# A change to a kernel

A Trainium2 kernel in raw Bass. Each change is traced through the code before it is run; then its result is given, and at the end why.

## The inputs

From the reference program:

~~~python
D_MODEL = 1024
BATCH = 1
SEQ = 1024
DEPTH = 1
CHUNK = 64
Q_BLOCK = 128
EPS = 1e-6
A_HEADS = 8
A_HEAD_DIM = 64
A_Q_LORA = 256
A_KV_LORA = 256
IDX_HEADS = 8
IDX_DIM = 64
IDX_TOPK_MAX = 256
ATTN_SCALE = A_HEAD_DIM ** -0.5
IDX_SCALE = (IDX_HEADS * IDX_DIM) ** -0.5
B_HEADS = 4
B_HEAD_DIM = 128
B_QK = B_HEADS * B_HEAD_DIM
CONV_WIDTH = 4
REL_BUCKETS = 32
REL_MAX_DIST = 128
MEM_LEN = 256
X_HEADS = 4
X_HEAD_DIM = 128
P_HEADS = 8
N_KEYS = 128
N_EXPERTS = N_KEYS * N_KEYS
P_TOPK = 16
P_QDIM = 256
P_TOKEN_BLOCK = 128
COL_WIDTHS = (A_Q_LORA, A_KV_LORA, IDX_DIM, IDX_HEADS, B_QK, B_QK, B_QK, B_QK, B_HEADS, B_HEADS)
IN_COLS = sum(COL_WIDTHS)
MIX_WIDTH = A_HEADS * A_HEAD_DIM + B_HEADS * B_HEAD_DIM
kernel_name = 'hybrid_dsa_gdn_peer_block'
~~~

The reference program's inputs, by name, type and shape:

~~~text
x: float32 [1, 1024, 1024]
mem: float32 [1, 256, 1024]
g_mix: float32 [1, 1024]
w_in: float32 [1, 1024, 2640]
g_cq: float32 [1, 256]
g_ckv: float32 [1, 256]
g_kidx: float32 [1, 64]
w_uq: float32 [1, 256, 8, 64]
w_iq: float32 [1, 256, 8, 64]
w_uk: float32 [1, 256, 8, 64]
w_uv: float32 [1, 256, 8, 64]
rel_bias: float32 [32, 8]
conv_w: float32 [1, 4, 1536]
A_log: float32 [1, 4]
dt_bias: float32 [1, 4]
g_onorm: float32 [1, 128]
w_out: float32 [1, 1024, 1024]
g_cross: float32 [1, 1024]
g_mem: float32 [1, 1024]
wq_x: float32 [1, 1024, 4, 128]
wk_x: float32 [1, 1024, 4, 128]
wv_x: float32 [1, 1024, 4, 128]
wo_x: float32 [1, 4, 128, 1024]
g_ffn: float32 [1, 1024]
w_pq: float32 [1, 1024, 8, 256]
sub_keys: float32 [1, 8, 2, 128, 128]
u_emb: float32 [1, 16384, 1024]
v_emb: float32 [1, 16384, 1024]
g_final: float32 [1024]
~~~

## The kernel

This version passes the check below. Parts that the changes do not touch are left out, as marked.

~~~python
from contextlib import ExitStack, contextmanager
import math
import numpy as np
import concourse.bass as bass
from concourse import mybir
P = 128
D_MODEL, SEQ = 1024, 1024
NT = SEQ // P
DK = D_MODEL // P
CHUNK = 64
EPS = 1e-6
A_HEADS, A_DIM, A_LORA = 8, 64, 256
IDX_HEADS, IDX_DIM, TOPK = 8, 64, 256
B_HEADS, B_DIM = 4, 128
B_QK = B_HEADS * B_DIM
# ... lines 16 to 30 left out
MASKED = -1e30
# ... lines 32 to 38 left out
AX = mybir.AxisListType
# ... lines 40 to 48 left out
    def then(self, ins):
        self.n += 1
        ins.then_inc(self.sem, 1)
        self.eng.wait_ge(self.sem, self.base + self.n)
def bcast(ap, axis, n):
    shape = list(ap.shape)
    shape.insert(axis, n)
    return ap.unsqueeze(axis).to_broadcast(shape)
def wait(eng, sem, value):
    if not isinstance(value, int) or value > 0:
        eng.wait_ge(sem, value)
# ... lines 60 to 64 left out
        last = pe.matmul(out, lhsT=ll, rhs=rh, start=False, stop=(k == chunks - 1))
# ... lines 66 to 73 left out
def norm_transposed(nc, name, src, dram, gain, ident, outT, tiles, outL=None):
    with ExitStack() as ctx:
        sb = lambda n, sh: ctx.enter_context(nc.sbuf_tensor(f"{name}_{n}", sh, F32))
        ps = ctx.enter_context(nc.psum_tensor(f"{name}_ps", [P, 4, 512], F32))
# ... lines 78 to 93 left out
        def _(act):
            for t in range(tiles):
# ... lines 96 to 99 left out
                act.activation(junk[:, t % 2, :], src[:, t, :], ACT.Square, accum_out=ssq[:, t:t + 1]).then_inc(s["squared"], 1)
# ... lines 101 to 103 left out
            for b in range(0 if outL else 1, groups * DK, 1 if outL else 2):
                k, g = b // groups, b % groups
                act.wait_ge(s["transposed"], b + 1)
                act.activation(outT[:, k, g * per * P:(g + 1) * per * P], ps[:, b % 4, 0:per * P], ACT.Copy, scale=gain[:, k:k + 1]).then_inc(s["evac_s"], 1)
# ... lines 108 to 139 left out
def project(nc, a, hT, hL, lat, ident):
# ... lines 141 to 143 left out
    with ExitStack() as ctx:
# ... lines 145 to 150 left out
        square = sb("pj_square", [P, NT, P])
# ... lines 152 to 161 left out
        def _(sp):
            sp.dma_start(cw[:, :, :], a["conv_w"]).then_inc(s["cw_loaded"], 16)
            for c in range(chunks):
                wait(sp, s["wc_low"], c)
                sp.dma_start(wc[:, :, :], w_in[:, :, COL_QKV + c * P:COL_QKV + (c + 1) * P]).then_inc(s["wc_loaded"], 16)
            for i, (col, to, width) in enumerate(pieces):
                wait(sp, s["wt_low"], i - 1)
# ... lines 169 to 175 left out
        def _(pool):
            for c in range(chunks):
                pool.wait_ge(s["stage_ready"], c + 1)
                pool.dma_start(a["nat"][:, :, c * P:(c + 1) * P].rearrange("t p n -> p t n"), stage[:, c % 2]).then_inc(s[f"stored{c % 2}"], 16)
# ... lines 180 to 222 left out
        def _(act):
            def chunk_high(c):
                act.wait_ge(s["wc_loaded"], 16 * (c + 1))
                wait(act, s["chunk_done"], c - 1)
                act.activation(wch[:, c % 2], wc[:, :, :], ACT.Copy).then_inc(s["wc_high"], 1)
            def square_out(c):
                act.wait_ge(s["nat_done"], c + 1)
                wait(act, s["summed"], c)
                act.activation(square[:, :, :], pst[:, c % 2, :].rearrange("p (t n) -> p t n", t=NT), ACT.Square).then_inc(s["squared"], 1)
# ... lines 232 to 234 left out
            def piece_high(i):
                width = pieces[i][2]
                act.wait_ge(s[f"wt_loaded{i % 2}"], 32 * (i // 2 + 1))
                wait(act, s["tok_done"], (i - 1) * NT)
                act.activation(wth[i % 2][:, :, 0:width], wt[:, i % 2, :, 0:width], ACT.Copy).then_inc(s["wt_high"], 1)
            chunk_high(0)
            for c in range(chunks):
# ... lines 242 to 248 left out
                act.activation(raw[:, c % 2, CONV - 1:], psn[:, 2 * (c % 2):2 * (c % 2) + 2, :].rearrange("p a n -> p (a n)"), ACT.Copy).then_inc(s["raw_ready"], 1)
# ... lines 250 to 256 left out
            for i, (col, to, width) in enumerate(pieces):
                if i + 1 < len(pieces):
                    piece_high(i + 1)
                for t in range(NT):
                    act.wait_ge(s["tok_done"], n + 1)
                    if to is not None:
                        act.activation(lat[:, t, to:to + width], psn[:, n % 4, 0:width], ACT.Copy).then_inc(s["tok_evac"], 1)
# ... lines 264 to 270 left out
        def _(dve):
# ... lines 272 to 278 left out
            def stage_out(c):
                src = pst[:, c % 2, :].rearrange("p (t n) -> p t n", t=NT)
                if c < normed:
                    dve.wait_ge(s["squared"], c + 1)
                    dve.tensor_reduce(ssq[:, :], square[:, :, :], AX.X, ALU.add).then_inc(s["summed"], 1)
# ... lines 284 to 291 left out
                if c < normed:
                    dve.tensor_tensor(stage[:, c % 2], src, bcast(rinv[:, :], 2, P), ALU.mult).then_inc(s["stage_ready"], 1)
# ... lines 294 to 315 left out
def delta_gates(nc, a, lat, beta, g, eg, etail, dch, beg, tri):
    H = B_HEADS
    with ExitStack() as ctx:
# ... lines 319 to 321 left out
        ps = ctx.enter_context(nc.psum_tensor("dg_ps", [P, 128], F32))
# ... lines 323 to 329 left out
        def _(act):
            act.activation(beta[:, :, :], lat[:, :, N_B:N_B + H], ACT.Sigmoid).then_inc(s["beta_ready"], 1)
# ... lines 332 to 350 left out
        def _(dve):
            row = lambda r: bcast(r[:, :], 1, NT)
            dve.wait_ge(s["rows_loaded"], 32)
            dve.tensor_tensor(gate[:, :, :], lat[:, :, N_A:N_A + H], row(dtb), ALU.add).then_inc(s["dt_added"], 1)
            dve.wait_ge(s["negexp_done"], 1)
            dve.tensor_scalar(soft[:, :, :], soft[:, :, :], 1.0, None, ALU.add).then_inc(s["plus_one_done"], 1)
            dve.wait_ge(s["log_done"], 1)
            dve.scalar_tensor_tensor(soft[:, :, :], gate[:, :, :], 0.0, soft[:, :, :], ALU.max, ALU.add).then_inc(s["soft_ready"], 1)
# ... lines 359 to 368 left out
            dve.tensor_tensor(beg[:, :, :], beta[:, :, :], eg[:, :, :], ALU.mult).then_inc(s["done"], 1)
def shape_constants():
    i = np.arange(P)
    same = (i[:, None] // CHUNK) == (i[None, :] // CHUNK)
    j_le_i = i[:, None] <= i[None, :]
    even = np.repeat((i < CHUNK)[:, None], P, 1)
    tri = np.stack([same & j_le_i, same, even, ~even], 1)
    lower = same & (i[:, None] >= i[None, :])
    lev = [(i[:, None] // (2 * b) == i[None, :] // (2 * b)) & (i[:, None] // b % 2 == 1) & (i[None, :] // b % 2 == 0) for b in (1, 2, 4, 8, 16, 32)]
    rel = np.arange(NREL) - (NEAR - 1)
    half, exact = REL_BUCKETS // 2, REL_BUCKETS // 4
    n = np.abs(rel)
    large = exact + (np.log(np.maximum(n, exact).astype(np.float32) / np.float32(exact)) / np.float32(math.log(REL_MAX_DIST / exact)) * np.float32(half - exact)).astype(np.int32)
    bucket = np.where(rel > 0, half, 0) + np.where(n < exact, n, np.minimum(large, half - 1))
    b = np.arange(REL_BUCKETS)[:, None]
    relhot = (b == bucket[None, :]).astype(np.float32) - (b == half - 1).astype(np.float32)
# ... lines 385 to 391 stand in the diff
    }
def sparse_prepare(nc, a, proj, gains, consts, idx_keys, keys_hl, v, widx, near):
    with ExitStack() as ctx:
        sb = lambda n, sh, dt=F32: ctx.enter_context(nc.sbuf_tensor(n, sh, dt))
        w = {n: sb(f"sp_{n}", [P, 2, 512]) for n in ("w_iq", "w_uq", "w_uk", "w_uv")}
# ... lines 397 to 437 left out
        def _(act):
            n = 0
            for g, (col, width) in enumerate(((0, A_LORA), (A_LORA, A_LORA), (N_IDX, IDX_DIM))):
                for t in range(NT):
                    if n >= 2:
                        act.wait_ge(s["squared"], n - 1)
                    act.activation(junk[:, n % 2, 0:width], proj[:, t, col:col + width], ACT.Square, accum_out=ssq[:, g, t:t + 1]).then_inc(s["squared"], 1)
# ... lines 445 to 449 left out
            for i, (j, half) in enumerate(banks):
                act.wait_ge(s["transposed"], i + 1)
                out = latT[:, j] if j < 4 else idxT
                act.activation(out[:, half * 512:(half + 1) * 512], pt[i % 8][:, :], ACT.Copy, scale=gains[:, j:j + 1]).then_inc(s["lat_ready"], 1)
            act.wait_ge(s["lat_ready"], len(banks))
            act.activation(idx_high[:, :], idxT[:, :], ACT.Copy).then_inc(s["idx_high_ready"], 1)
            act.activation(idx_keys[0:IDX_DIM, :], idxT[0:IDX_DIM, :], ACT.Copy)
            for i, (name, src, dst, scale, m, half) in enumerate(heads):
# ... lines 458 to 460 left out
                act.activation(parts[:, i % 4, 0, :], pt[i % 8][:, :], ACT.Copy, scale=scale).then_inc(s["high_ready"], 1)
        @block.tensor
        def _(pe):
            pe.wait_ge(s["relb_loaded"], 16)
            pe.matmul(pt[7][0:A_HEADS, 0:NREL], lhsT=relb[:, :], rhs=consts["relhot"], start=True, stop=True).then_inc(s["bias_mm"], 1)
# ... lines 466 to 491 left out
            for j in range(4):
                i = len(heads) + NT + j
                pe.wait_ge(s["evac"], i - 7)
                pe.matmul(pt[i % 8][:, :], lhsT=consts["flip"], rhs=shifted[:, 2 * j:2 * j + 2, :].rearrange("p h c -> p (h c)"), start=True, stop=True).then_inc(s["proj_mm"], 1)
        @block.vector
        def _(dve):
# ... lines 498 to 504 left out
            for g in range(2):
                dve.tensor_tensor(proj[:, :, g * A_LORA:(g + 1) * A_LORA], proj[:, :, g * A_LORA:(g + 1) * A_LORA], bcast(rinv[:, g], 2, A_LORA), ALU.mult).then_inc(s["normed"], 1)
            for twice in range(2):
                last = dve.tensor_tensor(keys[:, :, twice, :], proj[:, :, N_IDX:N_IDX + IDX_DIM], bcast(rinv[:, 2], 2, IDX_DIM), ALU.mult)
# ... lines 509 to 517 left out
                dve.tensor_copy(v[:, t, :], pt[i % 8][:, :]).then_inc(s["evac"], 1)
            for j in range(4):
                i = len(heads) + NT + j
                dve.wait_ge(s["proj_mm"], i + 1)
                dve.tensor_copy(near[:, 2 * j:2 * j + 2, :].rearrange("p h c -> p (h c)"), pt[i % 8][:, :]).then_inc(s["evac"], 1)
def mixers(nc, a, heads, gatings, lat, mix, consts):
# ... lines 524 to 530 stand in the diff
    HEAD_FILL, INDEX_FILL = 2, 2
    with ExitStack() as ctx:
        sb = lambda n, sh, dt=F32: ctx.enter_context(nc.sbuf_tensor(n, sh, dt))
        flat = lat[:, :, :].rearrange("p t c -> p (t c)")
        tile4 = lambda at: flat[:, at:at + W4].rearrange("p (h n) -> p h n", h=B)
        score = [flat[:, 0:SEQ], sb("mx_score", [P, SEQ])[:, :]]
        logit = [flat[:, SEQ:2 * SEQ], flat[:, 2 * SEQ:3 * SEQ], sb("mx_logit", [P, SEQ])[:, :]]
        dstr, intra, mT = (tile4(3 * SEQ + i * W4) for i in range(3))
# ... lines 539 to 543 left out
        nat, zs = sb("mx_nat", [P, 2, 3 * B, P]), sb("mx_zs", [P, 2, B, P])
        square = sb("mx_square", [P, B, P])
        gon = sb("mx_gon", [P, P])
        oss, orinv, power = sb("mx_oss", [P, B]), sb("mx_orinv", [P, B]), sb("mx_power", [P, B])
        state = sb("mx_state", [P, 2, B, P])
# ... lines 549 to 555 stand in the diff
        psO = ps[:, 7, :]
        psY, psX = (ps[:, 2, 0:256], ps[:, 1, 0:256]), (ps[:, 4, :], ps[:, 3, :])
        pq, pk, pd, pg, pc, px, po = (ps[:, i, :].rearrange("p (h n) -> p h n", h=B) for i in range(7))
# ... lines 559 to 565 stand in the diff
        uses, nidx, nhead = [], 0, 0
        for b in range(NT):
            if FIRST <= b + 1 < NT:
                for h in range(H):
                    uses.append((b + 1, "index", h, nidx))
# ... lines 571 to 576 left out
        def _(sp):
# ... lines 578 to 586 left out
            def load_delta(t):
                wait(sp, s["nat_free"], t - 1)
                sp.dma_start(nat[:, t % 2].rearrange("p h n -> p (h n)"), a["nat"][t]).then_inc(s[f"nat{t % 2}"], 16)
                sp.dma_start(zs[:, t % 2].rearrange("p h n -> p (h n)"), a["silu_z"][t]).then_inc(s[f"zs{t % 2}"], 16)
# ... lines 591 to 604 left out
        def _(pe):
# ... lines 606 to 620 left out
            def transpose_probs(n):
                b, h = divmod(n, H)
                pe.wait_ge(s["exp_done"], n + 1)
                wait(pe, s["prob_ready"], n)
                for j in range(b + 1):
                    last = pe.transpose(psT[:, j * P:(j + 1) * P], logit[n % 3][:, j * P:(j + 1) * P], ident)
                last.then_inc(s["prob_mm"], 1)
            def weigh_values(n):
                b, h = divmod(n, H)
                pe.wait_ge(s["prob_ready"], n + 1)
                if h == 0:
                    wait(pe, s["out_done"], b)
                for j in range(b + 1):
                    last = pe.matmul(psO[:, h * A_DIM:(h + 1) * A_DIM], lhsT=probT[:, n % 2, j, :], rhs=v[:, j, h * A_DIM:(h + 1) * A_DIM], start=(j == 0), stop=(j == b))
# ... lines 635 to 640 stand in the diff
                    pe.transpose(pk[:, h], nat[:, t % 2, B + h, :], ident)
                for h in range(B):
                    last = pe.transpose(pd[:, h], qd[:, h, :], ident)
                last.then_inc(s["transposed"], 1)
                pe.wait_ge(s["diag_ready"], t + 1)
                pe.matmul(ps[:, 3, :], lhsT=consts["ones"], rhs=diag[:, :, :].rearrange("p h n -> p (h n)"), start=True, stop=True).then_inc(s["row_mm"], 1)
                pe.wait_ge(s["qT_ready"], t + 1)
                for h in range(B):
                    pe.matmul(pc[:, h], lhsT=kT_[:, h, :], rhs=kT_[:, h, :], start=True, stop=True)
                for h in range(B):
                    last = pe.matmul(px[:, h], lhsT=qT_[:, h, :], rhs=kT_[:, h, :], start=True, stop=True)
                last.then_inc(s["kk_mm"], 1)
                pe.wait_ge(s["m_ready"], t + 1)
                for h in range(B):
                    pe.transpose(pq[:, h], m[:, h, :], ident)
                for h in range(B):
                    last = pe.transpose(pk[:, h], intra[:, h, :], ident)
                last.then_inc(s["mT_mm"], 1)
                pe.wait_ge(s["qdT_ready"], t + 1)
                pe.wait_ge(s["intraT_ready"], t + 1)
                for l in range(5):
                    pe.wait_ge(s["c_ready"], t * 5 + l + 1)
                    for pair in range(2):
                        pe.wait_ge(s["inv_ready"], t * 11 + (2 * l + pair if l else 1))
                        for h in range(2):
                            last = pe.matmul(psY[pair][:, h * P:(h + 1) * P], lhsT=cT[:, 2 * pair + h, :], rhs=inv[:, pair, 1, h, :], start=True, stop=True)
                        last.then_inc(s["y_mm"], 1)
                    for pair in range(2):
                        pe.wait_ge(s["y_ready"], t * 10 + 2 * l + pair + 1)
# ... lines 670 to 674 left out
                        last.then_inc(s["x_mm"], 1)
                pe.wait_ge(s["inv_ready"], t * 11 + 11)
                pe.wait_ge(s["side_ready"], t + 1)
                for h in range(B):
                    pe.matmul(px[:, h], lhsT=kbg[:, h, :], rhs=inv[:, h // 2, 0, h % 2, :], start=True, stop=True)
                for h in range(B):
                    last = pe.matmul(pc[:, h], lhsT=inv[:, h // 2, 0, h % 2, :], rhs=vb[:, h, :], start=True, stop=True)
                last.then_inc(s["uw_mm"], 1)
                pe.wait_ge(s["wT_ready"], t + 1)
                for c in range(2):
                    r = slice(c * CHUNK, (c + 1) * CHUNK)
                    pe.wait_ge(s["state_ready"], 2 * t + c + 1)
                    for h in range(B):
                        last = pe.matmul(pd[r, h], lhsT=wT[:, h, r], rhs=state[:, c, h, :], start=True, stop=True)
                    last.then_inc(s["vp_mm"], 1)
                    pe.wait_ge(s["vnew_ready"], 2 * t + c + 1)
                    for h in range(B):
                        last = pe.matmul(pq[:, h], lhsT=ktail[r, h, :], rhs=vnew[r, h, :], start=True, stop=True)
                    last.then_inc(s["kv_mm"], 1)
# ... lines 694 to 696 left out
                    last.then_inc(s["o_mm"], 1)
            for b in range(NT):
                if b >= FIRST:
# ... lines 700 to 704 left out
                    pe.wait_ge(s["state_ready"], 2 * DELTAS[b][-1] + 3)
# ... lines 706 to 719 left out
        def _(act):
            def probs_out(n):
                b = n // H
                act.wait_ge(s["prob_mm"], n + 1)
                wait(act, s["out_mm"], n - 1)
                act.activation(probT[:, n % 2, 0:b + 1, :].rearrange("p j q -> p (j q)"), psT[:, 0:(b + 1) * P], ACT.Copy).then_inc(s["prob_ready"], 1)
            def delta(t):
                act.wait_ge(s["transposed"], t + 1)
                act.activation(kT_[:, :, :], pk, ACT.Copy)
                act.activation(qT_[:, :, :], pq, ACT.Copy).then_inc(s["qT_ready"], 1)
                act.wait_ge(s["dexp_ready"], t + 1)
                act.activation(decay[:, :, :], decay[:, :, :], ACT.Exp).then_inc(s["decay_ready"], 1)
                act.activation(qdT[:, :, :], pd, ACT.Copy).then_inc(s["qdT_ready"], 1)
                act.wait_ge(s["mT_mm"], t + 1)
                act.activation(intraT[:, :, :], pk, ACT.Copy).then_inc(s["intraT_ready"], 1)
                for i in range(10):
                    pair = i % 2
                    act.wait_ge(s["y_mm"], t * 10 + i + 1)
# ... lines 738 to 743 stand in the diff
                    delta(t)
                if FIRST <= b + 1 < NT:
                    for h in range(H):
                        i, n = taken[b + 1, "index", h]
                        act.wait_ge(s["dots_mm"], i + 1)
# ... lines 749 to 753 left out
                for h in range(H):
                    n = b * H + h
                    act.wait_ge(s["max_ready"], n + 1)
                    act.activation(logit[n % 3][:, 0:W], logit[n % 3][:, 0:W], ACT.Exp, bias=nmax[:, b % 2, h:h + 1], accum_out=rsum[:, b % 2, h:h + 1]).then_inc(s["exp_done"], 1)
                    if h >= 1:
                        probs_out(n - 1)
                probs_out(n)
        @block.gpsimd
        def _(pool):
# ... lines 763 to 768 stand in the diff
                pool.tensor_tensor(vb[:, :, :], nat[:, t % 2, 2 * B:], wide(beta, t), ALU.mult)
                pool.tensor_tensor(kbg[:, :, :], nat[:, t % 2, B:2 * B], wide(beg, t), ALU.mult)
                wait(pool, s["o_mm"], 2 * t)
# ... lines 772 to 777 stand in the diff
        @block.vector
        def _(dve):
            order = Order(dve, s["vorder"])
            idents = bcast(ident, 1, B)
            def top_rounds(b):
                keys = score[b % 2][:, 0:(b + 1) * P]
# ... lines 784 to 787 left out
                    order.then(dve.match_replace(keys, top8[:, :], keys, TAKEN))
                    yield
                order.then(dve.tensor_scalar(keys, keys, -1e38, MASKED, ALU.is_gt, ALU.mult))
            def outputs(b):
                dve.wait_ge(s["out_mm"], H * (b + 1))
# ... lines 793 to 810 stand in the diff
                dve.wait_ge(s["m_ready"], t + 1)
                pairs = lambda z: z.rearrange("p (a b) n -> p a b n", a=2)
                order.then(dve.tensor_tensor(inv[:, :, 1], pairs(m[:, :, :]), pairs(bcast(lev, 1, B)), ALU.mult))
                order.then(dve.tensor_tensor(inv[:, :, 1], pairs(idents), inv[:, :, 1], ALU.subtract))
                fill()
                dve.wait_ge(s["mT_mm"], t + 1)
                order.then(dve.tensor_copy(mT, pq))
                dve.tensor_tensor(cT[:, :, :], mT, bcast(levT[:, 1, :], 1, B), ALU.mult).then_inc(s["c_ready"], 1)
                order.then(dve.tensor_tensor(inv[:, :, 0], pairs(mT), pairs(bcast(levT[:, 0, :], 1, B)), ALU.mult))
                dve.tensor_tensor(inv[:, :, 0], pairs(idents), inv[:, :, 0], ALU.subtract).then_inc(s["inv_ready"], 1)
                dve.wait_ge(s["inv_ready"], t * 11 + 1)
                for l in range(5):
                    if l < 4:
                        dve.wait_ge(s["y_mm"], t * 10 + 2 * l + 2)
                        dve.tensor_tensor(cT[:, :, :], mT, bcast(levT[:, l + 2, :], 1, B), ALU.mult).then_inc(s["c_ready"], 1)
                    fill()
                    for pair in range(2):
                        dve.wait_ge(s["x_mm"], t * 10 + 2 * l + pair + 1)
                        out = inv[:, pair].rearrange("p a h n -> p (a h n)")[:, 0:512 if l < 4 else 256]
# ... lines 830 to 837 stand in the diff
                    order.then(dve.tensor_tensor(state[:, 1 - c], state[:, c], bcast(dch[:, c, t, :], 2, P), ALU.mult))
                    dve.wait_ge(s["vp_mm"], 2 * t + c + 1)
                    dve.tensor_tensor(vnew[r, :, :], u[r, :, :], pd[r], ALU.subtract).then_inc(s["vnew_ready"], 1)
                    if c == 0:
                        fill()
                    dve.wait_ge(s["kv_mm"], 2 * t + c + 1)
# ... lines 844 to 855 stand in the diff
            order.then(dve.memset(state[:, :, :, :], 0.0))
            dve.sem_inc(s["state_ready"], 1)
            def index_head(b, h):
                i, n = taken[b, "index", h]
                keys = score[b % 2][:, 0:(b + 1) * P]
# ... lines 861 to 863 left out
                else:
                    ins = dve.scalar_tensor_tensor(keys, logit[n % 3][:, 0:(b + 1) * P], widx[:, b, h:h + 1], keys, ALU.mult, ALU.add)
                ins.then_inc(s["relu_used"], 1)
                dve.wait_ge(s["relu_used"], n + 1)
            def head(b, h):
# ... lines 869 to 871 left out
                wait(dve, s["prob_mm"], n - 2)
                dve.tensor_tensor(logit[n % 3][:, 0:W], psS[:, i % 2, 0:W], score[b % 2][:, 0:W], ALU.add).then_inc(s["logit_done"], 1)
# ... lines 874 to 876 left out
                order.then(dve.tensor_tensor(tail, tail, near[:, h, NEAR - (W - lo):NEAR], ALU.add))
                dve.tensor_reduce(nmax[:, b % 2, h:h + 1], logit[n % 3][:, 0:W], AX.X, ALU.max, negate=True).then_inc(s["max_ready"], 1)
# ... lines 879 to 882 left out
            for b in range(NT):
# ... lines 884 to 892 left out
                if b < FIRST:
                    order.then(dve.memset(score[b % 2][:, 0:W], 0.0))
                    order.then(dve.memset(score[b % 2][0:CHUNK, W - CHUNK:W], MASKED))
# ... lines 896 to 900 left out
def mix_out(nc, a, mix, x, ident):
    with ExitStack() as ctx:
# ... lines 903 to 911 left out
        def _(sp):
            for k in range(DK):
                wait(sp, s["w_low"], k - 1)
# ... lines 915 to 917 left out
        def _(pe):
            def transposes(t):
                wait(pe, s["mix_low"], t - 1)
# ... lines 921 to 924 left out
            for t in range(NT):
# ... lines 926 to 928 left out
                for half in range(2):
                    n = 2 * t + half
                    cols = slice(half * 512, (half + 1) * 512)
                    wait(pe, s["y_added"], n - 3)
# ... lines 933 to 938 left out
                    last.then_inc(s["y_mm"], 1)
        @block.scalar
        def _(act):
            def mix_high(t):
                act.wait_ge(s["transposed"], t + 1)
                wait(act, s["y_mm"], 2 * (t - 1))
                act.activation(mixh[:, t % 2], pst[:, t % 2], ACT.Copy).then_inc(s["mix_high"], 1)
            mix_high(0)
            for k in range(DK):
                act.wait_ge(s[f"w_loaded{k % 2}"], 16 * (k // 2 + 1))
                act.activation(wh[:, k, :], w[:, k % 2, :], ACT.Copy).then_inc(s["w_high"], 1)
# ... lines 950 to 952 left out
        def _(dve):
# ... lines 954 to 961 left out
            for t in range(NT):
                if t + 1 < NT:
                    mix_low(t + 1)
                for half in range(2):
                    xr = x[:, t, half * 512:(half + 1) * 512]
                    dve.wait_ge(s["y_mm"], 2 * t + half + 1)
                    dve.tensor_tensor(xr, xr, psy[:, (2 * t + half) % 4, :], ALU.add).then_inc(s["y_added"], 1)
def cross_project(nc, a, hT, memT, qT, kT, v):
    with ExitStack() as ctx:
        w = {n: ctx.enter_context(nc.sbuf_tensor(f"cp_{n}", [P, DK, 512], F32)) for n in ("wk_x", "wv_x", "wq_x")}
        ps = ctx.enter_context(nc.psum_tensor("cp_ps", [P, 4, 512], F32))
# ... lines 973 to 996 left out
def cross_attend(nc, a, qT, kT, v, x, ident):
    H, SCALE = X_HEADS, X_DIM ** -0.5
    with ExitStack() as ctx:
# ... lines 1000 to 1015 left out
        def _(pe):
            def logits(t):
                wait(pe, s["exp_done"], t)
# ... lines 1019 to 1021 left out
            def output(t):
                pe.wait_ge(s["oT_ready"], t + 1)
                wait(pe, s["y_added"], t)
# ... lines 1025 to 1027 left out
                last.then_inc(s["y_mm"], 1)
            logits(0)
            pe.wait_ge(s["wo_loaded"], 16)
            for t in range(NT):
# ... lines 1032 to 1044 left out
                last.then_inc(s["o_mm"], 1)
            output(NT - 1)
        @block.scalar
        def _(act):
            def exps(t):
                act.wait_ge(s["max_ready"], t + 1)
                wait(act, s["probT_mm"], t - 1)
# ... lines 1052 to 1055 left out
            for t in range(NT):
                act.wait_ge(s["probT_mm"], t + 1)
                wait(act, s["o_mm"], t)
                act.activation(probT[:, :, :, :], psT[:, :, :, :], ACT.Copy).then_inc(s["probT_ready"], 1)
                if t + 1 < NT:
                    exps(t + 1)
                act.wait_ge(s["o_mm"], t + 1)
                act.activation(oT[:, :, :], psO[:, :, :], ACT.Copy).then_inc(s["oT_ready"], 1)
        @block.vector
        def _(dve):
            order = Order(dve, s["vorder"])
            def softmax(t):
# ... lines 1068 to 1072 left out
                dve.tensor_tensor(prob[:, t % 2], prob[:, t % 2], bcast(rinv[:, :], 2, MEM), ALU.mult).then_inc(s["prob_ready"], 1)
            def add_output(t):
                dve.wait_ge(s["y_mm"], t + 1)
                dve.tensor_tensor(x[:, t, :], x[:, t, :], psY[:, :, :].rearrange("p a n -> p (a n)"), ALU.add).then_inc(s["y_added"], 1)
# ... lines 1077 to 1083 left out
def route_scores(nc, a, hT, hL, top, topi):
    NS = 2 * P_HEADS
    with ExitStack() as ctx:
# ... lines 1087 to 1129 left out
        def _(act):
            def scores_out(i):
# ... lines 1132 to 1134 left out
                act.activation(sc[:, i % 2].rearrange("p t k -> p (t k)"), pss[:, i % 2, :], ACT.Copy).then_inc(s["s_ready"], 1)
            def weights_high(i):
# ... lines 1137 to 1139 left out
                act.activation(wh[:, i % 2], w[:, i % 2], ACT.Copy).then_inc(s["w_high"], 1)
            weights_high(0)
            for i in range(NS):
# ... lines 1143 to 1147 left out
                act.activation(qT[:, i % 2, :], psq[:, i % 2, :], ACT.Copy).then_inc(s["q_ready"], 1)
# ... lines 1149 to 1175 left out
def route_gates(nc, a, top, topi, consts):
# ... lines 1177 to 1184 left out
    ident, iota, starts = consts["ident"], consts["iota"], consts["row_starts"]
    with ExitStack() as ctx:
# ... lines 1187 to 1199 left out
        ps = ctx.enter_context(nc.psum_tensor("rg_ps", [P, 2, T, P], F32))
# ... lines 1201 to 1205 left out
        def _(dve):
# ... lines 1207 to 1213 left out
            def choose(t):
# ... lines 1215 to 1234 left out
                dve.tensor_tensor(gate, best[:, :, :], bcast(best[:, :, 0], 2, K), ALU.subtract).then_inc(s["shifted"], 1)
# ... lines 1236 to 1243 left out
                dve.tensor_tensor(col[:, :], colr[:, :], low3f[:, :], ALU.add).then_inc(s["col_ready"], 1)
                yield
                dve.tensor_tensor(hot[:, 0], bcast(posf[:, :], 2, K), bcast(starts, 1, H * K), ALU.is_ge).then_inc(s["rows_made"], 1)
# ... lines 1247 to 1257 left out
                dve.tensor_reduce(sel[:, t % 2, 0, :], hot[:, 0, :, 0:K // 2], AX.X, ALU.add).then_inc(s["sel_ready"], 1)
                dve.wait_ge(s["sel_ready"], t + 1)
            def one_hots(t):
                for m in range(UNITS):
                    dve.wait_ge(s["gate_mm"], t * UNITS + m + 1)
                    for c, hot_, ready in ((0, hot1, "hot1_made"), (1, hot2, "hot2_ready")):
                        key = routeT[:, t % 2, c, m * T:(m + 1) * T]
                        dve.tensor_tensor(hot_[:, m % SLOTS], bcast(iota, 1, T), bcast(key, 2, P), ALU.is_equal).then_inc(s[ready], 1)
# ... lines 1266 to 1275 left out
        def _(pool):
            order = Order(pool, s["porder"])
            def second_keys(t):
# ... lines 1279 to 1284 left out
                pool.tensor_tensor(hot[:, 1, :, 0:K // 2], hot[:, 1, :, 0:K // 2], hot[:, 1, :, K // 2:], ALU.add).then_inc(s["hot_weighed"], 1)
            def first_keys(t):
                pool.wait_ge(s["rows_made"], t + 1)
                order.then(pool.tensor_tensor(hot4(0), hot4(0), bcast(steps[:, t], 2, K), ALU.mult))
                pool.tensor_tensor(hot[:, 0, :, 0:K // 2], hot[:, 0, :, 0:K // 2], hot[:, 0, :, K // 2:], ALU.add).then_inc(s["rows_weighed"], 1)
# ... lines 1290 to 1320 left out
        def _(act):
# ... lines 1322 to 1324 left out
            def routes(t):
# ... lines 1326 to 1328 left out
                act.activation(routeT[:, t % 2], psR[:, t % 2, 0:3 * P].rearrange("p (a n) -> p a n", a=3), ACT.Copy).then_inc(s["route_ready"], 1)
# ... lines 1330 to 1335 left out
            def leave(t, p, m, slot):
                act.wait_ge(s["gate_mm"], m + (SLOTS + (2 * t + p) * UH + 1))
                act.activation(gates[:, p, :, bass.ds(m * T, T)], ps[:, slot].rearrange("j n i -> j i n"), ACT.Copy).then_inc(s["evac"], 1)
# ... lines 1339 to 1366 left out
def experts(nc, a, x):
# ... lines 1368 to 1370 left out
    with ExitStack() as ctx:
# ... lines 1372 to 1390 left out
        def groups_second_done(eng, n, j, back):
            wait(eng, s["y_mm"], (n - j % 2) * NY - (back - 1) * G * NY)
        @block.sync
        def _(sp):
            sp.dma_start(hh[:, :, :].bitcast(F32), a["h_high"]).then_inc(s["h_loaded"], 16)
            sp.dma_start(hl[:, :, :].bitcast(F32), a["h_low"]).then_inc(s["h_loaded"], 16)
            def loads(n, j):
                wait(sp, s["u_low"], n)
                sp.dma_start(u_sb[:, :, :], a["u_emb"][bass.ds(n, 1)].rearrange("a p k e -> p (a k) e")).then_inc(s["u_loaded"], 16)
                wait(sp, s["v_low"], n)
                sp.dma_start(v_sb[:, :], a["v_emb"][bass.ds(n, 1)].rearrange("a e d -> e (a d)")).then_inc(s["v_loaded"], 16)
                wait(sp, s["weighed"], n)
# ... lines 1403 to 1405 left out
        def _(pe):
            def first(n, j):
                pe.wait_ge(s["u_low"], n + 1)
                wait(pe, s["gelu_done"], n - 1)
# ... lines 1410 to 1413 left out
            def second(n, j):
# ... lines 1415 to 1418 left out
                for y in range(NY):
                    t, half = (q * NY + y) // 2, y % 2
                    toks, cols = slice(t * P, (t + 1) * P), slice(half * 512, (half + 1) * 512)
                    wait(pe, s["y_added"], (n - G) * NY + y - 3)
                    product(pe, psY[:, y % 4, :], lambda c: (wh[:, p, c, toks], wl[:, p, c, toks]), lambda c: (vh[:, p, c, cols], vl[:, p, c, cols]), G).then_inc(s["y_mm"], 1)
# ... lines 1424 to 1432 left out
        def _(act):
            def u_high(n, j):
                act.wait_ge(s["u_loaded"], n * 16 + 16)
                wait(act, s["act_mm"], n - 1)
                act.activation(uh[:, j % 2], u_sb[:, :, :], ACT.Copy).then_inc(s["u_high"], 1)
            def slot(n, j):
# ... lines 1439 to 1442 left out
                act.activation(vh[:, j // 2, j % 2, :], v_sb[:, :], ACT.Copy).then_inc(s["v_high"], 1)
                act.wait_ge(s["act_mm"], n + 1)
                wait(act, s["w_low"], n)
                act.activation(act_sb[:, :], psA[:, j % 2, :], ACT.Gelu).then_inc(s["gelu_done"], 1)
                act.wait_ge(s["weighed"], n + 1)
                act.activation(wh[:, j // 2, j % 2, :], act_sb[:, :], ACT.Copy).then_inc(s["w_high"], 1)
# ... lines 1449 to 1451 left out
        def _(dve):
# ... lines 1453 to 1457 left out
            def add(n, j, sums):
                for y in sums if not isinstance(n, int) or n >= G else ():
                    t, half = ((j % 2) * NY + y) // 2, y % 2
                    xr = x[:, t, half * 512:(half + 1) * 512]
                    dve.wait_ge(s["y_mm"], (n - G) * NY + y + 1)
                    dve.tensor_tensor(xr, xr, psY[:, y % 4, :], ALU.add).then_inc(s["y_added"], 1)
            def slot(n, j):
# ... lines 1465 to 1471 left out
                add(n, j, range(2))
                dve.wait_ge(s["w_high"], n + 1)
                low(wl[:, j // 2, j % 2, :], act_sb[:, :], wh[:, j // 2, j % 2, :]).then_inc(s["w_low"], 1)
                add(n, j, range(2, NY))
            u_low(0, 0)
            chunks(dve, slot)
            for n in range(N_KEYS, N_KEYS + G):
                add(n, n % 4, range(NY))
def final_norm(nc, a, x, out):
    with ExitStack() as ctx:
# ... lines 1482 to 1484 left out
        s = ctx.enter_context(phase(nc, "final", "gain_loaded eps_ready squared rooted inverted y_ready stored"))
        block = ctx.enter_context(nc.Block())
        @block.sync
        def _(sp):
            sp.dma_start(gain[:, :], a["g_final"].partition_broadcast(P)).then_inc(s["gain_loaded"], 16)
            for t in range(NT):
                sp.wait_ge(s["y_ready"], t + 1)
# ... lines 1492 to 1494 left out
        def _(act):
            for t in range(NT):
                if t >= 2:
                    act.wait_ge(s["squared"], t - 1)
                act.activation(junk[:, t % 2, :], x[:, t, :], ACT.Square, accum_out=ssq[:, t:t + 1]).then_inc(s["squared"], 1)
# ... lines 1500 to 1503 left out
        def _(dve):
            dve.memset(epst[:, :], EPS).then_inc(s["eps_ready"], 1)
            dve.wait_ge(s["gain_loaded"], 16)
            dve.wait_ge(s["rooted"], 1)
            dve.reciprocal(rinv[:, :], root[:, :]).then_inc(s["inverted"], 1)
            dve.wait_ge(s["inverted"], 1)
# ... lines 1510 to 1516 stand in the diff
    whole = lambda t: t[tuple(slice(None) for _ in t.shape)]
    with ExitStack() as ctx:
        def sb(stack, name, shape, dt=F32, side="left"):
            return stack.enter_context(nc.sbuf_tensor(name, shape, dt, side=side))
        small = {n: sb(ctx, f"c_{n}", list(a[f"c_{n}"].shape)) for n in CONSTANTS}
        small |= {n: sb(ctx, f"s_{n}", [P, w]) for n, w in GAINS.items()}
        load_all(nc, "constants", [(whole(t), a[f"c_{n}" if n in CONSTANTS else n]) for n, t in small.items()])
        consts = {n: whole(t) for n, t in small.items()}
        ident = consts["ident"]
# ... lines 1526 to 1528 left out
        with ExitStack() as sub:
            hT, hL = sb(sub, "mixT", [P, DK, SEQ], F32R), sb(sub, "mixL", [P, DK, SEQ], F32R)
            with nc.sbuf_tensor("x_in", [P, NT, D_MODEL], F32, side="right") as x_in:
                norm_transposed(nc, "norm_mix", x_in, a["x"], gain("g_mix"), ident, hT, NT, hL)
            project(nc, a, hT, hL, lat, ident)
        wide = sb(front, "wide", [P, DK, SEQ])
        with ExitStack() as mixer:
            gatings = [sb(mixer, n, [P, NT, B_HEADS]) for n in ("beta", "g", "eg", "etail")] + [sb(mixer, "dch", [P, 2, NT, B_HEADS]), sb(mixer, "beg", [P, NT, B_HEADS])]
# ... lines 1537 to 1542 left out
            sparse_prepare(nc, a, lat, small["g_lat"], consts, idx_keys, keys_hl, v, widx[:, :, :], near[:, :, :])
            masks = {n: sb(mixer, f"c_{n}", list(a[f"c_{n}"].shape)) for n in DELTA_CONSTANTS}
            load_all(nc, "masks", [(whole(t), a[f"c_{n}"]) for n, t in masks.items()])
            mixers(nc, a, (idx_keys, keys_hl, v, widx, near), gatings, lat, wide, consts | {n: whole(t) for n, t in masks.items()})
        stream = sb(ctx, "stream", [P, NT, D_MODEL], side="right")
        probe("mix", wide)
        mix_out(nc, a, wide, stream, ident)
        probe("x1", stream)
        with ExitStack() as cross:
            memT = sb(cross, "memT", [P, DK, MEM])
            xqT, xkT, xv = sb(cross, "xqT", [P, X_HEADS, SEQ]), sb(cross, "xkT", [P, X_HEADS, MEM]), sb(cross, "xv", [P, MEM // P, 512])
            norm_transposed(nc, "norm_cross", stream, None, gain("g_cross"), ident, wide, NT)
            with nc.sbuf_tensor("mem_in", [P, MEM // P, D_MODEL], F32) as mem_in:
                norm_transposed(nc, "norm_mem", mem_in, a["mem"], gain("g_mem"), ident, memT, MEM // P)
# ... lines 1557 to 1570 left out
def kernel(**inputs):
# ... lines 1572 to 1575 left out
    arrays = {
        "x": g["x"][0], "mem": g["mem"][0], "w_in": g["w_in"][0],
        "g_mix": column(g["g_mix"][0]), "g_cross": column(g["g_cross"][0]), "g_mem": column(g["g_mem"][0]), "g_ffn": column(g["g_ffn"][0]),
        "g_lat": np.stack([*g["g_cq"][0].reshape(2, P), *g["g_ckv"][0].reshape(2, P), np.tile(g["g_kidx"][0], 2)], 1),
# ... lines 1580 to 1596 left out
    a["nat"] = nc.dram_tensor("nat", (NT, P, 3 * B_QK), F32).ap()
# ... lines 1598 to 1608 left out
~~~

## The check

Each version is built for the chip and then run in the instruction-level simulator with its race detector on. The run must end, and the outputs must be finite and agree with the reference within bounds. A version can fail by a data race, a semaphore race, a deadlock, NaN or inf, wrong values, a read of memory that it has not written, or a refusal by the build. The simulator fills memory that was never written with NaN and refuses most reads of bytes that still belong to an earlier tile. The race detector takes semaphore waits and drains, with what follows from them, as order. Queue order serves between TensorE's matmuls and transposes, except in the row-tile case below; on another engine it does not order a compute instruction's write after an earlier compute instruction's read, whatever the distance. It also counts as data races, when nothing orders them, two engines on one PSUM bank and 32-partition quadrant, reads included; two matmuls from different row tiles of one tiling mode into one bank and quadrant; and two Pool instructions in which different Q7 cores both read or both write the same 16 partitions, the cores being counted from each operand's start partition. A wait on an engine's compute instruction covers its earlier compute instructions. Most reads of SBUF or PSUM bytes last written under another tensor's name are refused, padding included.

## Change 1, to the kernel above

~~~diff
--- before.py
+++ after.py
@@ -385,7 +385,7 @@
     f = lambda z: np.ascontiguousarray(z).astype(np.float32)
     return {
         "ident": f(np.eye(P)), "flip": f(np.eye(P)[::-1]), "ones": f(np.ones((P, P))), "tri": f(tri),
-        "dmask": f(np.where(lower, 0, MASKED)), "strict": f(lower & (i[:, None] > i[None, :])),
+        "dmask": f(np.where(lower, 0, MASKED)),
         "lev": f(lev[0]), "levT": f(np.stack([z.T for z in lev], 1)),
         "row_starts": f(np.broadcast_to(np.concatenate([[0], np.arange(16, 72, 8), np.arange(72, 80)]), (P, P_TOPK))),
         "relhot": f(relhot), "iota": f(np.broadcast_to(i[None, :], (P, P))),
@@ -524,7 +524,7 @@
     H, B, W4 = A_HEADS, B_HEADS, B_HEADS * P
     idx_keys, keys_hl, v, widx, near = heads
     beta, g, eg, etail, dch, beg = gatings
-    ident, dmask, strict, lev, levT = (consts[n] for n in ("ident", "dmask", "strict", "lev", "levT"))
+    ident, dmask, lev, levT = (consts[n] for n in ("ident", "dmask", "lev", "levT"))
     FIRST = TOPK // P
     DELTAS = {2: (0,), 3: (1,), 4: (2,), 5: (3,), 6: (4, 5), 7: (6, 7)}
     FILL = {2: 4, 3: 4, 4: 4, 5: 3, 6: 2, 7: 2}
@@ -549,7 +549,7 @@
         inv = sb("mx_inv", [P, 2, 2, 2, P])
         cT, y, diag, vnew, qd, vb, kbg, ktail, qT_, kT_, qdT, decay, intraT = (
             sb(f"mx_{n}", [P, B, P]) for n in ("cT", "y", "diag", "vnew", "qd", "vb", "kbg", "ktail", "qT", "kT", "qdT", "decay", "intraT"))
-        u, m, wT, o = diag, qd, kT_, y
+        u, m, wT, o = cT, qd, kT_, y
         ps = ctx.enter_context(nc.psum_tensor("mx_ps", [P, 8, 512], F32))
         psS = ps[:, 0:4, :].rearrange("p (a b) n -> p a (b n)", a=2)
         psT = ps[:, 4:6, :].rearrange("p a n -> p (a n)")
@@ -559,7 +559,7 @@
         s = ctx.enter_context(phase(nc, "mix",
             "gon_loaded index_loaded head_loaded nat0 nat1 zs0 zs1 vorder porder power_ready dots_mm relu_done relu_used logit_done max_ready exp_done prob_mm prob_ready out_mm out_done "
             "nat_free side_ready diag_ready qd_ready transposed qT_ready qdT_ready row_mm kk_mm dexp_ready decay_ready m_ready mT_mm intraT_ready "
-            "c_ready y_mm y_ready x_mm uw_mm wT_ready vp_mm vnew_ready kv_mm o_mm inv_ready state_ready oss_ready orinv_ready zg_ready"))
+            "c_ready y_mm y_ready x_mm uw_mm wT_ready u_ready vp_mm vnew_ready kv_mm o_mm inv_ready state_ready oss_ready orinv_ready zg_ready"))
         block = ctx.enter_context(nc.Block())
         one = lambda z, t: z[:, t, :]
         wide = lambda z, t: bcast(z[:, t, :], 2, P)
@@ -635,6 +635,7 @@
                 last.then_inc(s["out_mm"], 1)
             def delta(t):
                 pe.wait_ge(s["qd_ready"], t + 1)
+                pe.wait_ge(s["state_ready"], 2 * t + 1)
                 for h in range(B):
                     pe.transpose(pq[:, h], nat[:, t % 2, h, :], ident)
                 for h in range(B):
@@ -738,6 +739,12 @@
                     act.activation(y[:, 2 * pair:2 * pair + 2, :].rearrange("p h n -> p (h n)"), psY[pair], ACT.Copy).then_inc(s["y_ready"], 1)
                 act.wait_ge(s["uw_mm"], t + 1)
                 act.activation(wT[:, :, :], px, ACT.Copy).then_inc(s["wT_ready"], 1)
+                act.activation(u[:, :, :], pc, ACT.Copy).then_inc(s["u_ready"], 1)
+                act.wait_ge(s["o_mm"], 2 * t + 2)
+                wait(act, s["orinv_ready"], t)
+                for h in range(B):
+                    last = act.activation(square[:, h, :], po[:, h], ACT.Square, accum_out=oss[:, h:h + 1])
+                last.then_inc(s["oss_ready"], 1)
             for b in range(NT):
                 W = (b + 1) * P
                 for t in DELTAS.get(b, ()):
@@ -763,6 +770,14 @@
             order = Order(pool, s["porder"])
             order.then(pool.memset(power[:, :], -0.5))
             pool.wait_ge(s["gon_loaded"], 16)
+            def decayed(t):
+                pool.wait_ge(s[f"nat{t % 2}"], 16 * (t // 2) + 16)
+                if t >= 1:
+                    pool.wait_ge(s["mT_mm"], t)
+                    pool.wait_ge(s["c_ready"], (t - 1) * 5 + 1)
+                pool.tensor_tensor(qd[:, :, :], nat[:, t % 2, 0:B], wide(eg, t), ALU.mult).then_inc(s["qd_ready"], 1)
+                pool.tensor_tensor(diag[:, :, :], bcast(ident, 1, B), wide(g, t), ALU.mult).then_inc(s["diag_ready"], 1)
+            decayed(0)
             for t in range(NT):
                 pool.wait_ge(s[f"nat{t % 2}"], 16 * (t // 2) + 16)
                 wait(pool, s["uw_mm"], t)
@@ -772,6 +787,8 @@
                 pool.tensor_tensor(ktail[:, :, :], nat[:, t % 2, B:2 * B], wide(etail, t), ALU.mult).then_inc(s["side_ready"], 1)
                 pool.wait_ge(s[f"zs{t % 2}"], 16 * (t // 2) + 16)
                 pool.tensor_tensor(zs[:, t % 2], zs[:, t % 2], bcast(gon[:, :], 1, B), ALU.mult).then_inc(s["zg_ready"], 1)
+                if t + 1 < NT:
+                    decayed(t + 1)
                 pool.wait_ge(s["oss_ready"], t + 1)
                 order.then(pool.tensor_scalar(orinv[:, :], oss[:, :], 1.0 / B_DIM, EPS, ALU.mult, ALU.add))
                 pool.tensor_tensor(orinv[:, :], orinv[:, :], power[:, :], ALU.pow).then_inc(s["orinv_ready"], 1)
@@ -793,18 +810,13 @@
                 order.then(dve.reciprocal(rinv[:, :], rsum[:, b % 2, :]))
                 dve.tensor_tensor(mix[:, b, 0:H * A_DIM].rearrange("p (h d) -> p h d", h=H), psO.rearrange("p (h d) -> p h d", h=H), bcast(rinv[:, :], 2, A_DIM), ALU.mult).then_inc(s["out_done"], 1)
             def delta(t, fill):
-                q, k = nat[:, t % 2, 0:B], nat[:, t % 2, B:2 * B]
-                dve.wait_ge(s[f"nat{t % 2}"], 16 * (t // 2) + 16)
-                dve.tensor_tensor(qd[:, :, :], q, wide(eg, t), ALU.mult).then_inc(s["qd_ready"], 1)
-                dve.tensor_tensor(diag[:, :, :], idents, wide(g, t), ALU.mult).then_inc(s["diag_ready"], 1)
                 fill()
                 dve.wait_ge(s["row_mm"], t + 1)
                 order.then(dve.scalar_tensor_tensor(decay[:, :, :], pg, -1.0, bcast(dmask, 1, B), ALU.mult, ALU.add))
                 dve.tensor_tensor(decay[:, :, :], decay[:, :, :], wide(g, t), ALU.add).then_inc(s["dexp_ready"], 1)
                 fill()
                 dve.wait_ge(s["decay_ready"], t + 1)
-                order.then(dve.tensor_tensor(dstr, decay[:, :, :], bcast(strict, 1, B), ALU.mult))
-                order.then(dve.tensor_tensor(dstr, dstr, wide(beta, t), ALU.mult))
+                order.then(dve.tensor_tensor(dstr, decay[:, :, :], wide(beta, t), ALU.mult))
                 dve.wait_ge(s["kk_mm"], t + 1)
                 dve.tensor_tensor(intra, px, decay[:, :, :], ALU.mult)
                 dve.tensor_tensor(m[:, :, :], pc, dstr, ALU.mult).then_inc(s["m_ready"], 1)
@@ -830,8 +842,7 @@
                         dve.tensor_tensor(out, out, psX[pair][:, 0:512 if l < 4 else 256], ALU.subtract).then_inc(s["inv_ready"], 1)
                     dve.wait_ge(s["inv_ready"], t * 11 + 2 * l + 3)
                 fill()
-                dve.wait_ge(s["uw_mm"], t + 1)
-                order.then(dve.tensor_copy(u[:, :, :], pc))
+                dve.wait_ge(s["u_ready"], t + 1)
                 for c in range(2):
                     r = slice(c * CHUNK, (c + 1) * CHUNK)
                     wait(dve, s["o_mm"], 2 * t + c)
@@ -844,12 +855,9 @@
                     dve.tensor_tensor(state[:, 1 - c], state[:, 1 - c], pq, ALU.add).then_inc(s["state_ready"], 1)
                     dve.wait_ge(s["state_ready"], 2 * t + c + 2)
                 fill()
-                dve.wait_ge(s["o_mm"], 2 * t + 2)
-                order.then(dve.tensor_copy(o[:, :, :], po))
-                order.then(dve.tensor_tensor(square[:, :, :], o[:, :, :], o[:, :, :], ALU.mult))
-                dve.tensor_reduce(oss[:, :], square[:, :, :], AX.X, ALU.add).then_inc(s["oss_ready"], 1)
                 dve.wait_ge(s["zg_ready"], t + 1)
-                order.then(dve.tensor_tensor(o[:, :, :], o[:, :, :], zs[:, t % 2], ALU.mult))
+                dve.wait_ge(s["oss_ready"], t + 1)
+                order.then(dve.tensor_tensor(o[:, :, :], po, zs[:, t % 2], ALU.mult))
                 fill()
                 dve.wait_ge(s["orinv_ready"], t + 1)
                 dve.tensor_tensor(mix[:, t, W4:].rearrange("p (h n) -> p h n", n=P), o[:, :, :], bcast(orinv[:, :], 2, P), ALU.mult).then_inc(s["nat_free"], 1)
@@ -1510,7 +1518,7 @@
             for t in range(NT):
                 dve.scalar_tensor_tensor(y[:, t, :], x[:, t, :], rinv[:, t:t + 1], gain[:, :], ALU.mult, ALU.mult).then_inc(s["y_ready"], 1)
 CONSTANTS = ("ident", "flip", "ones", "relhot", "iota", "row_starts")
-DELTA_CONSTANTS = ("dmask", "strict", "lev", "levT")
+DELTA_CONSTANTS = ("dmask", "lev", "levT")
 GAINS = {"g_mix": DK, "g_cross": DK, "g_mem": DK, "g_ffn": DK, "g_lat": 5}
 def hybrid_block(nc, a, out, probe=None):
     probe = probe or (lambda *args: None)
~~~

### Trace

1. Hunks in order.
 - The `strict` constant leaves `shape_constants`, the unpack and `DELTA_CONSTANTS`.
 - `u` becomes `cT` instead of `diag`.
 - Semaphore `u_ready` is new.
 - PE `delta` gains a wait on `state_ready >= 2t+1`.
 - ACT copies `pc` (bank 4) to `u`, then squares `po` (bank 6) into `square` and `oss`.
 - Pool gains `decayed`, writing `qd` and `diag`; `decayed(0)` runs first and `decayed(t+1)` sits before the `oss_ready` wait.
 - DVE loses the `qd`/`diag` products, the `strict` product, the `u` copy, and the `o` copy, square and reduction. It now multiplies `po` by `zs` directly.

2. Does `m` without `strict` change values? `decay` has `dmask` with 0 on the diagonal, so `m` now has a non-zero diagonal. Its readers are `m * lev`, and `mT` times `levT[0]` to `levT[5]`. Each `lev` needs `i // b % 2 == 1` and `j // b % 2 == 0`, which is false for i = j, and the six levels b = 1..32 cover exactly the strict lower part of a 64 block. `intra` never used `strict`. The values are the same.

3. `u` on `cT`. At t, the last reads of `cT` are the level 4 `y_mm` matmuls. ACT writes `u` after `uw_mm >= t+1`, later on PE. DVE reads `u` in both `vnew` subtractions after `u_ready >= t+1`. The next write of `cT` is DVE's at t+1, after `mT_mm >= t+2`. PE reaches that only past `vnew_ready >= 2t+2`, so the reads are complete. `u` is SBUF and `pd` PSUM, legal for DVE. The bytes carry the tensor name of `cT` throughout.

4. PSUM bank 4. ACT reads `pc` after `wT_ready` has already released PE. PE then writes `pd` (bank 2), `pq` (bank 0) and, by the printed naming, `po` (bank 6). The next bank 4 writers are `psT` or the next `kk_mm`. They come after PE's wait on `vnew_ready`, which follows DVE's `u_ready` wait, so ACT's read is over.

5. Pool's write of `qd`, which is also `m`. For t=0 nothing precedes. `decayed(1)` waits for `mT_mm >= 1` and `c_ready >= 1`. PE's transposes of `m` are covered by the first. DVE's `m * lev` at t=0 comes before the first `c_ready`, so it is covered by the second. For t=4, `c_ready >= 16` is the first increment of delta 3, and `mT_mm >= 4` is delta 3's. For t=7 they are 31 and 7. `diag` is read only by `row_mm`, before `mT_mm`. DVE writes the next `m` after `kk_mm`, which follows PE's transposes of `qd`.

6. Removing DVE's `qd_ready` also removed an implied order: it used to show that DVE had finished with the PSUM banks. PE now overwrites banks 0, 1, 2 on Pool's word. Within consecutive deltas (4 then 5), DVE's reads of `pq`, `pd` and `psX` precede the `state_ready` increment. `state_ready` starts at 1 and rises by 2 per delta, so `2t+1` means that delta t-1's state is done. For t=5 that is 11.

7. Between blocks, `psS` covers banks 0-3, read by DVE in `head` and presumably by ACT for the indexer's relu. `state_ready` does not cover these. Could PE start `delta` while the last logits are being read? PE's `transpose_probs(n)` waits for `exp_done >= n+1`. ACT's Exp waits for `max_ready`, which follows DVE's PSUM read. ACT's stream runs `probs_out(n)` of the last head before the next `delta`, and needs `prob_mm`. PE's `delta` itself needs ACT's `qT_ready`. So in any version that ends, the last transpose precedes `delta` on PE. That covers DVE's logits and ACT's earlier relus. The PE loop's own lines are left out, but this relation forces their order.

8. Banks 3, 4, 5. `row_mm` writes bank 3 after `diag_ready`. Its old readers (`pg`, `psX[1]`) precede `state_ready >= 2t+1`. `kk_mm` writes banks 4 and 5 after `qT_ready`, which covers ACT's earlier `wT` and `u` copies.

9. Bank 6. ACT squares after `o_mm >= 2t+2`; DVE reads after `oss_ready >= t+1`, so the two engines do not overlap. The next `po` write follows `vnew_ready` of t+1, issued after DVE's `order.then` product. Closed for both readers.

10. `oss` and `square`. ACT's next writes wait for `orinv_ready >= t`, which follows Pool's read of `oss` and, through `oss_ready`, ACT's own earlier writes. At t=0 no wait is needed. Four activations each fill one column of `oss`; the last one's increment covers the others on ACT.

11. `orinv`. Pool's write at t+1 used to follow DVE's read at t through DVE's own `oss_ready`, now ACT's. The chain is longer: the mix product at t, then `vnew_ready` at t+1, then `o_mm`, ACT, `oss_ready`, Pool. It still holds.

12. `o` on `y`. DVE writes it after `u_ready`, hence after every `x_mm`. ACT rewrites `y` at t+1 after `y_mm`, which follows DVE's `c_ready`, later than the mix product.

13. `nat`. DVE no longer reads it. PE's reads follow `qd_ready`, whose Pool instruction waited for the load. The buffer of t is refilled for t+2 after `nat_free >= t+1`; that increment follows `orinv_ready`, later on Pool than `decayed(t)`, and follows PE's work of t.

14. Deadlock? Pool in trip t blocks for load t+1, which needs `nat_free >= t`, that is delta t-1 finished; its `orinv_ready` is already issued. It also blocks for `mT_mm >= t+1` and the first `c_ready` of t, which need, of Pool's signals of t, only `qd_ready` and `diag_ready`, issued one trip earlier. `side_ready` and `zg_ready` precede the block. ACT's new wait for `o_mm` needs PE and DVE's `vnew`, and DVE gets `u_ready` before it. PE's new wait needs delta t-1 on DVE only. The SP lines that place `load_delta(t+1)` are left out; only `nat_free` is visible as its condition.

15. Legality. Pool's operands are SBUF, all from partition 0, so core shares match. ACT reads PSUM and writes fp32 SBUF. One semaphore is added and a constant buffer removed, so space shrinks.

16. No fault is found. The riskiest new access is PE's transposes into banks 0-2 on Pool's early `qd_ready`. It is closed by `pe.wait_ge(s["state_ready"], 2 * t + 1)` together with the `exp_done` wait in `transpose_probs`. The remaining doubt is SP's unseen load order. The forecast is a pass.

Verdict before the run: it passes the check (chance of passing: 84 in 100).

### Result

The version passed the check.

## Why change 1 passed

A near version failed with a data race:

~~~text
PsumBankConflict: PSUM bank conflict (core 0): DVE READ(mx_ps) and the earlier PE WRITE(mx_ps) both use PSUM bank 0, partitions 0-31, and nothing orders them: the earlier instruction is PE instruction #3028 and engine DVE is only synchronized with PE instructions through #3018.
Prior Instruction I-5097 :  PE Matmult out=[dt.float32@mx_ps_set+128:[[4096, 128], [1, 128]]] in=[dt.float32@c_ident_set:[[128, 128], [1, 128]], dt.float32@mx_nat_set+1664:[[3072, 128], [1, 128]]] start_tensor_calc=True stop_tensor_calc=True is_transpose=True tile_size=(128, 128) tile_position=(0, 0) 
[cut]
~~~

From that version to this one:

~~~diff
--- before.py
+++ after.py
@@ -636,4 +636,5 @@
             def delta(t):
                 pe.wait_ge(s["qd_ready"], t + 1)
+                pe.wait_ge(s["state_ready"], 2 * t + 1)
                 for h in range(B):
                     pe.transpose(pq[:, h], nat[:, t % 2, h, :], ident)
~~~

The weak point is the start of PE's `delta`, where the transposes write `pq`, `pk` and `pd` (banks 0, 1, 2). In the kernel before the change, DVE made `qd` itself. Its `qd_ready` increment therefore came after its reads in the previous delta, and PE's wait on it covered those reads. With `decayed` on Pool, `qd_ready` for t+1 needs, of PE's and DVE's work in delta t, only `mT_mm` and the first `c_ready`, so it says nothing about DVE's later reads.

The line `pe.wait_ge(s["state_ready"], 2 * t + 1)` restores that order. Its last counted increment is DVE's `state[:, 1 - c]` plus `pq` at c = 1 of delta t-1.

The near version lacked only this line. Its message names a PE transpose of `mx_nat_set+1664` into `mx_ps_set+128`. Offset 1664 is 1536 + 128, so this is slot 1, head 1, written to `pq[:, 1]` in bank 0, and t is odd. The DVE instruction is not named. It is likely the `pq` addition of the previous delta in a back-to-back pair such as 4 then 5.

The rule is that two engines on one PSUM bank and quadrant must be ordered. It comes from the message and the stated check. The Trainium skill's PSUM page says the same of the chip.

The trace in hindsight. The forecast was right. Step 6 decided it: it saw that the removed DVE `qd_ready` had carried an order, and closed the gap with `state_ready`, 11 for t = 5 (2·5 + 1). The near version's message bears out that risk. Recounted and correct: `c_ready` 16 and 31 with `mT_mm` 4 and 7 in step 5, and the six levels in step 2. Step 7 rested on PE loop lines left out, and inferred their order from ACT's `prob_mm` and PE's `qT_ready`. Steps 4 and 9 leaned on the unprinted `po` matmuls. Step 14 left SP's load order open. The pass settles these for the simulator; no chip run is shown.

To carry over. When a producer moves from one engine to another, list what the old engine's increment also proved about its earlier PSUM reads, and check that the consumer has another wait covering them before it overwrites those banks.
